# A change to a kernel

A Trainium2 kernel in Tile for eight cores. Each change is traced through the code before it is run; then its result is given, and at the end why.

## The inputs

From the reference program:

~~~python
D_MODEL = 2048
BATCH = 1
SEQ = 512
DEPTH = 1
CHUNK = 64
N_BRANCH = 4
BRANCH_W = D_MODEL // 4
GMLP_BLOCK = 128
GMLP_GROUPS = 4
GMLP_GW = BRANCH_W // GMLP_GROUPS
HEAD_DIM = 64
N_Q_HEADS = BRANCH_W // HEAD_DIM
N_KV_HEADS = 2
Q_PER_KV = N_Q_HEADS // N_KV_HEADS
WINDOW = 128
WIN_CHUNKS = WINDOW // CHUNK
POOL_WINDOWS = (2, 4, 8, 16)
POOL_GROUPS = 4
POOL_GW = BRANCH_W // POOL_GROUPS
POOL_OUT_GW = D_MODEL // POOL_GROUPS
CONV_W = 31
D_FF = -(-8 * D_MODEL // (3 * 256)) * 256
IN_A = 2 * BRANCH_W
IN_B_Q = N_Q_HEADS * HEAD_DIM
IN_B_KV = N_KV_HEADS * HEAD_DIM
IN_B = IN_B_Q + 2 * IN_B_KV
IN_C = BRANCH_W
IN_D = 2 * BRANCH_W
D_IN = IN_A + IN_B + IN_C + IN_D
NEG = float(np.finfo(np.float32).min)
kernel_name = "hybrid_gated_parallel_mixers_chunk_causal"
_drawn_inputs = setup_float32
def setup_float32(seed: int = 0) -> dict:
    key = jax.random.key(0)
    ks = jax.random.split(key, 32)
    L, D = DEPTH, D_MODEL
    def nrm(k, shape, scale):
        return jax.random.normal(k, shape, jnp.float32) * scale
    def gain(k, shape):
        return 1.0 + nrm(k, shape, 0.05)
    return {
        "x": nrm(ks[0], (BATCH, SEQ, D), 1.0),
        "norm_mix_pre": gain(ks[1], (L, D)),
        "norm_mix_post": gain(ks[2], (L, D)),
        "norm_ffn_pre": gain(ks[3], (L, D)),
        "norm_ffn_post": gain(ks[4], (L, D)),
        "w_in": nrm(ks[5], (L, D, D_IN), D ** -0.5),
        "a_vnorm_g": gain(ks[6], (L, BRANCH_W)),
        "a_vnorm_b": nrm(ks[7], (L, BRANCH_W), 0.02),
        "a_w_s": nrm(ks[8], (L, GMLP_GROUPS, GMLP_BLOCK, GMLP_BLOCK), GMLP_BLOCK ** -0.5),
        "a_b_s": gain(ks[9], (L, GMLP_GROUPS, GMLP_BLOCK)),
        "a_w_out": nrm(ks[10], (L, BRANCH_W, D), BRANCH_W ** -0.5),
        "b_sinks": nrm(ks[11], (L, N_Q_HEADS), 0.5),
        "b_w_out": nrm(ks[12], (L, BRANCH_W, D), BRANCH_W ** -0.5),
        "c_w_map": nrm(ks[13], (L, POOL_GROUPS, POOL_GW, POOL_OUT_GW), POOL_GW ** -0.5),
        "c_scale": gain(ks[14], (L, D)),
        "d_w_dw": nrm(ks[15], (L, CONV_W, BRANCH_W), CONV_W ** -0.5),
        "d_b_dw": nrm(ks[16], (L, BRANCH_W), 0.02),
        "d_ln_g": gain(ks[17], (L, BRANCH_W)),
        "d_ln_b": nrm(ks[18], (L, BRANCH_W), 0.02),
        "d_w_out": nrm(ks[19], (L, BRANCH_W, D), BRANCH_W ** -0.5),
        "w_gate": nrm(ks[20], (L, N_BRANCH, D, D), D ** -0.5),
        "b_gate": nrm(ks[21], (L, N_BRANCH, D), 0.02),
        "w_o": nrm(ks[22], (L, D, D), D ** -0.5),
        "w_ffn_in": nrm(ks[23], (L, D, 2 * D_FF), D ** -0.5),
        "w_ffn_out": nrm(ks[24], (L, D_FF, D), D_FF ** -0.5),
    }
def setup_float32(seed=0):
    import zlib
    import numpy as np
    out = dict(_drawn_inputs(seed))
    spreads = {}
    factors = {'a_vnorm_g': 3.343,
     'a_vnorm_b': 8.0,
     'a_b_s': 3.03,
     'b_sinks': 8.0,
     'd_b_dw': 3.766,
     'd_ln_g': 2.732,
     'd_ln_b': 8.0,
     'b_gate': 8.0}
    for name, (base, spread) in spreads.items():
        noise = np.random.default_rng([zlib.crc32(name.encode()), seed]).standard_normal(out[name].shape)
        drawn = base * np.exp(spread * noise) if base else spread * noise
        out[name] = __import__('jax').numpy.asarray(drawn.astype(out[name].dtype))
    for name, factor in factors.items():
        out[name] = (out[name] * factor).astype(out[name].dtype)
    return out
def setup_inputs():
    return {k: jnp.asarray(v).astype(jnp.bfloat16) for k, v in setup_float32(0).items()}
~~~

## The kernel

This version passes the check below.

~~~python
import ml_dtypes
import numpy as np
import concourse.bass as bass
from concourse import mybir
AX = ("core_a", "core_b", "hbm")
G = [list(range(8))]
BF = mybir.dt.bfloat16
F32 = mybir.dt.float32
ACT = mybir.ActivationFunctionType
ALU = mybir.AluOpType
X = mybir.AxisListType.X
D = 2048
KB = 1024
def input_shard_spec():
    last = (None, None, AX)
    return {
        "w_in": last, "w_gate": (None, None, None, AX), "b_gate": last,
        "a_w_out": last, "b_w_out": last, "d_w_out": last, "w_o": last, "w_ffn_out": last,
        "c_scale": (None, AX), "norm_mix_post": (None, AX),
        "norm_ffn_pre": (None, AX), "norm_ffn_post": (None, AX),
    }
def _tables():
    band = np.zeros((8, 128, 4, 64), np.float32)
    for pid in range(8):
        for g, w in enumerate((2, 4, 8, 16)):
            for t in range(64):
                T = pid * 64 + t
                cnt = min(T + 1, w)
                for s in range(T - cnt + 1, T + 1):
                    row = s - pid * 64 if s >= pid * 64 else 64 + s - (pid - 1) * 64
                    band[pid, row, g, t] += 1.0 / cnt
                band[pid, t, g, t] -= 1.0
    par = np.ones((8, 128, 1), np.float32)
    par[0::2, 64:] = 0.0
    mask = np.zeros((8, 1, 4, 64), np.float32)
    mask[0] = -1e30
    return band.astype(ml_dtypes.bfloat16), par, mask.astype(ml_dtypes.bfloat16)
def kernel(tc, ins, outs):
    nc = tc.nc
    out = outs[0]
    I = ins
    pid = nc.sync.partition_id()
    pid_pe = nc.tensor.partition_id()
    band_np, par_np, mask_np = _tables()
    band_d = nc.inline_tensor(band_np)
    par_d = nc.inline_tensor(par_np)
    mask_d = nc.inline_tensor(mask_np)
    id_d = nc.inline_tensor(np.eye(128, dtype=np.float32).astype(ml_dtypes.bfloat16))
    import contextlib
    with contextlib.ExitStack() as st:
        P = st.enter_context(tc.sbuf_pool(name="sb", bufs=1))
        PP = st.enter_context(tc.tile_pool(name="ps", bufs=1, space=bass.MemoryType.PSUM))
        st.enter_context(tc.manual_schedule())
        def T(name, shape, dt, off):
            return P.tile(shape, dt, name=name, tag=name, offset=off)
        class Arena:
            def __init__(self, lo, hi):
                self.o, self.hi = lo, hi
            def __call__(self, name, shape, dt):
                n = int(np.prod(shape[1:])) * (2 if dt == BF else 4)
                t = T(name, shape, dt, self.o)
                self.o += (n + 31) // 32 * 32
                assert self.o <= self.hi, (name, self.o, self.hi)
                return t
        def ps_mm():
            return PP.tile([128, 512], F32, name="mm", tag="mm", bufs=4)
        def ps_mx():
            return PP.tile([128, 512], F32, name="mx", tag="mx", bufs=2)
        def ps_tr32():
            return PP.tile([128, 512], F32, name="tr32", tag="tr", bufs=2)
        def ps_tr():
            return PP.tile([128, 1024], BF, name="tr", tag="tr", bufs=2)
        V, S_, PL, PE, SP = nc.vector, nc.scalar, nc.gpsimd, nc.tensor, nc.sync
        r0 = Arena(0, 45 * KB)
        xt = [r0(f"xt{i}", [128, D], BF) for i in range(2)]
        r0.o = 24 * KB
        w_in = r0("w_in", [128, 16, 416], BF)
        zh = r0("zh", [128, 8, 416], BF)
        hT = T("hT", [128, 16, 256], BF, 45 * KB)
        h1 = T("h1", [128, 2, 16, 128], BF, 53 * KB)
        hx = T("hx", [128, 2, 2, 128], BF, 102 * KB)
        vro = T("vro", [2, 128], BF, 103 * KB + 128)
        gow = T("gow", [128, 2], F32, 103 * KB + 384)
        sto = T("sto", [128, 2], F32, 103 * KB)
        sti = T("sti", [128, 8, 2], F32, 103 * KB + 64)
        wg = T("wg", [128, 4, 16, 256], BF, 61 * KB)
        sg = T("sg", [128, 4, 2, 512], BF, 94 * KB)
        mo1 = T("mo1", [128, 8, 64], BF, 102 * KB)
        mo2 = T("mo2", [128, 8, 64], BF, 103 * KB)
        sq = T("sq", [128, D], BF, 104 * KB)
        mT1 = T("mT1", [128, 8, 8, 64], BF, 104 * KB)
        mT2 = T("mT2", [128, 8, 8, 64], BF, 112 * KB)
        mx = Arena(120 * KB, 144 * KB)
        dg = [T(f"dg{i}", [128, 31, 128], BF, o) for i, o in enumerate((144 * KB, 152 * KB, 160 * KB + 512))]
        prod = T("prod", [128, 31, 64], F32, 178688)
        acc = T("acc", [128, 64], F32, 186624)
        rest = Arena(160 * KB + 512, 191 * KB)
        wo = rest("wo", [128, 16, 256], BF)
        wp = rest("wp", [128, 3, 4, 256], BF)
        yg_off = rest.o
        assert yg_off == 178688, yg_off
        yg = rest("yg", [128, 4, 256], F32)
        x1 = rest("x1", [128, 4, 256], F32)
        wc = rest("wc", [128, 256], BF)
        csc = rest("csc", [128, 256], BF)
        xs = rest("xs", [128, 4, 256], BF)
        ident = rest("ident", [128, 128], BF)
        vr = rest("vr", [16, 128], BF)
        vr2 = rest("vr2", [64, 128], BF)
        vT = rest("vT", [128, 48], F32)
        gpo = rest("gpo", [128, 256], BF)
        gfo = rest("gfo", [128, 256], BF)
        half = rest("half", [128, 2], F32)
        eps = rest("eps", [128, 1], F32)
        fnc = rest("fnc", [1, 16], BF)
        fnf = rest("fnf", [1, 8], F32)
        dmy = rest("dmy", [1, 8], F32)
        sm = rest("sm", [128, 96], F32)
        onr = rest("onr", [1, 128], BF)
        wrm = T("wrm", [128, 512], BF, 111 * KB)
        zsb = T("zsb", [64, 9, 416], BF, 112 * KB)
        dq = [T(f"dq{i}", [128, 128], BF, 110 * KB + 256 * i) for i in range(4)]
        rb = T("rb", [128, 512], BF, 108 * KB)
        aw = mx("aw", [64, 4, 128], BF)
        band = mx("band", [128, 4, 64], BF)
        vg = mx("vg", [128, 512], BF)
        vb = mx("vb", [128, 512], BF)
        snk = mx("snk", [128, 4], BF)
        wdw = mx("wdw", [31, 512], BF)
        par = mx("par", [128, 1], F32)
        mrow = mx("mrow", [1, 256], BF)
        bsr = mx("bsr", [64, 4], BF)
        wdT = mx("wdT", [128, 4, 31], BF)
        kv = mx("kv", [128, 4, 2, 64], BF)
        qb = mx("qb", [128, 4, 2, 64], BF)
        wsT = mx("wsT", [128, 4, 64], BF)
        smc = [0]
        def small(n, name):
            t = sm[:, smc[0]:smc[0] + n]
            smc[0] += n
            assert smc[0] <= 96
            return t
        def rsqrt(dst, src, n, scale, eps):
            V.tensor_scalar(dst, src, scale, eps, ALU.mult, ALU.add)
            PL.tensor_tensor(dst, dst, half[0:dst.shape[0], 0:n], ALU.pow)
        class Exchange:
            def __init__(self, *outs_, n):
                self.cm = tc.collective(replica_groups=G, shared_outs=list(outs_), sems=n)
                self.cc = self.cm.__enter__()
                self.n, self.i = n, 0
            def send(self, *pairs, pat="R p f -> S p R f", kw="repeat"):
                cc, inc, sem = self.cc, 0, self.cc.sems[self.i]
                self.i += 1
                for d, s_ in pairs:
                    inc += cc.remote_dma_broadcast_einops(d, s_, remote_sem=sem, **{kw: pat})
                cc.wait_inc(sem, inc, acquire=[d for d, _ in pairs])
                if self.i == self.n:
                    self.cm.__exit__(None, None, None)
        xin = I["x"]
        w_in_v = I["w_in"][0, :, :].rearrange("(k p) c -> p k c", p=128)
        def load_x(t, c=slice(0, D)):
            SP.dma_start(out=xt[t][:, c], in_=xin[0, t * 128:(t + 1) * 128, c])
        def load_xs(t):
            SP.dma_start(out=xs[:, t:t + 2, :],
                         in_=xin[0, t * 128:(t + 2) * 128, bass.ds(pid * 256, 256)].rearrange("(t p) c -> p t c", p=128))
        def load_win(q):
            SP.dma_start(out=w_in[:, 4 * q:4 * q + 4, :], in_=w_in_v[:, 4 * q:4 * q + 4, :])
        nc.scalar.dma_start(out=ident[:], in_=id_d[:, :])
        nc.scalar.dma_start(out=vr[0:16, :], in_=I["norm_mix_pre"][0, :].rearrange("(k p) -> k p", p=128))
        nc.scalar.dma_start(out=wdw[:], in_=I["d_w_dw"][0, :, :])
        V.memset(wrm[:], 1.0)
        V.memset(dmy[:], 0.0)
        S_.activation(dmy[:], dmy[:], ACT.Sqrt)
        V.memset(half[:], -0.5)
        V.memset(eps[:], 1e-6)
        V.memset(vr2[:], 0.0)
        V.memset(zsb[:, 0, :], 0.0)
        V.memset(onr[:], 1.0)
        PL.memset(qb[:], 0.0)
        exz = Exchange(h1[:], sti[:], zh[:], n=4)
        load_x(0, slice(0, 1024))
        load_x(0, slice(1024, 2048))
        load_win(0)
        load_x(1, slice(0, 1024))
        load_x(1, slice(1024, 2048))
        load_xs(2)
        SP.dma_start(out=vro[:], in_=I["norm_mix_pre"][0, bass.ds(pid * 256, 256)].rearrange("(k p) -> k p", p=128))
        load_win(1)
        load_win(2)
        load_win(3)
        p0 = (pid % 2) * 64
        def load_gate(b, q):
            SP.dma_start(out=wg[:, b, 8 * q:8 * q + 8, :],
                         in_=I["w_gate"][0, b, 1024 * q:1024 * q + 1024, :].rearrange("(k p) c -> p k c", p=128))
        tiny = [
            (vr2[18:26, :], I["b_gate"][0, :, :].rearrange("b (k p) -> (b k) p", p=128)),
            (vr2[16:18, :], I["norm_ffn_pre"][0, :].rearrange("(k p) -> k p", p=128)),
            (vr2[26:30, :], I["d_b_dw"][0, :].rearrange("(k p) -> k p", p=128)),
            (vr2[34:38, :], I["d_ln_g"][0, :].rearrange("(k p) -> k p", p=128)),
            (vr2[38:42, :], I["d_ln_b"][0, :].rearrange("(k p) -> k p", p=128)),
            (aw[:, :, 0:64], I["a_w_s"][0, :, bass.ds(p0, 64), bass.ds(p0, 64)].rearrange("g i j -> i g j")),
            (aw[:, :, 64:128], I["a_w_s"][0, :, bass.ds(p0, 64), 0:64].rearrange("g i j -> i g j")),
            (par[:], par_d[bass.ds(pid, 1), :, :].rearrange("o p c -> (o p) c")),
        ]
        for d, s_ in tiny:
            SP.dma_start(out=d, in_=s_)
        def fence(ap):
            SP.dma_start(out=fnc[0:1, 0:8], in_=ap)
        gT = vT[:, 0:16]
        r4 = small(4, "r4")
        ss4 = small(4, "ss4")
        def sqs(t):
            S_.activation(sq[:], xt[t][:], ACT.Square, accum_out=ss4[:, t:t + 1])
        def ms(t):
            V.tensor_scalar(ss4[:, t:t + 2], ss4[:, t:t + 2], 1.0 / D, 1e-6, ALU.mult, ALU.add)
            S_.activation(ss4[:, t:t + 2], ss4[:, t:t + 2], ACT.Sqrt)
        def rinv(t):
            V.reciprocal(r4[:, t:t + 2], ss4[:, t:t + 2])
            for u in range(t, t + 2):
                V.tensor_scalar(dq[u][:], ident[:], r4[:, u:u + 1], None, ALU.mult)
        def rbc(hf):
            rbp = ps_tr32()
            for t in range(2):
                PE.matmul(rbp[:, t * 128:t * 128 + 128], wrm[:, 0:128], dq[2 * hf + t][:], start=True, stop=True)
            V.tensor_copy(rb[:, hf * 256:hf * 256 + 256], rbp[:, 0:256])
        def hscale(k0, k1):
            hv = hT[:, k0:k1, :]
            V.tensor_tensor(hv, hv, rb[:, 0:256].unsqueeze(1).to_broadcast([128, k1 - k0, 256]), ALU.mult)
        def hscale1(t):
            hv = h1[:, t - 2, :, :]
            V.tensor_tensor(hv, hv, rb[:, t * 128:t * 128 + 128].unsqueeze(1).to_broadcast([128, 16, 128]), ALU.mult)
        def own():
            tr = ps_tr()
            PE.transpose(tr[0:128, 0:2], vro[0:2, :], ident[0:2, 0:2])
            V.tensor_copy(gow[:], tr[:, 0:2])
            tp = ps_tr32()
            for t in range(2):
                for kk in range(2):
                    o = (2 * t + kk) * 128
                    PE.matmul(tp[:, o:o + 128], xs[:, 2 + t, kk * 128:kk * 128 + 128], ident[:], start=True, stop=True)
            return tp
        def own_send(tp):
            for t in range(2):
                V.tensor_tensor(hx[:, t, :, :], tp[:, t * 256:t * 256 + 256].rearrange("p (k t) -> p k t", k=2),
                                gow[:].unsqueeze(2).to_broadcast([128, 2, 128]), ALU.mult)
                S_.activation(sq[:, 0:256], xs[:, 2 + t, :], ACT.Square, accum_out=sto[:, t:t + 1])
                exz.send((h1[:, t, :, :].rearrange("p (r k) t -> p r (k t)", k=2), hx[:, t, :, :].rearrange("p k t -> p (k t)")))
            exz.send((sti[:], sto[:]))
        def xpose(t, mid=None):
            for q in range(4):
                tp = ps_mm()
                for j in range(4):
                    k = q * 4 + j
                    PE.matmul(tp[:, j * 128:(j + 1) * 128], xt[t][:, k * 128:(k + 1) * 128],
                              ident[:], start=True, stop=True)
                if q == 0 and mid:
                    mid()
                V.tensor_tensor(hT[:, q * 4:q * 4 + 4, t * 128:(t + 1) * 128],
                                tp[:].rearrange("p (k t) -> p k t", k=4),
                                gT[:, q * 4:q * 4 + 4].unsqueeze(2).to_broadcast([128, 4, 128]), ALU.mult)
        zps = {}
        def zproj(t, ks=range(16)):
            if 0 in ks:
                zps[t] = ps_mx() if t < 2 else ps_mm()
            zp = zps[t]
            for k in ks:
                PE.matmul(zp[:, 0:416], hT[:, k, t * 128:(t + 1) * 128] if t < 2 else h1[:, t - 2, k, :], w_in[:, k, :], start=(k == 0), stop=(k == 15))
            if 15 not in ks:
                return
            S_.activation(zsb[:, 1 + 2 * t, :], zp[0:64, 0:416], ACT.Identity, scale=r4[0:64, t:t + 1])
            S_.activation(zsb[:, 2 + 2 * t, :], zp[64:128, 0:416], ACT.Identity, scale=r4[64:128, t:t + 1])
        def diag(g, eng, k0=0, k1=31):
            n = k1 - k0
            eng.tensor_tensor(dg[g][:, k0:k1, :], ident[:].unsqueeze(1).to_broadcast([128, n, 128]),
                              wdT[:, g, k0:k1].unsqueeze(2).to_broadcast([128, n, 128]), ALU.mult)
        wps = ps_mx()
        def warm(n):
            for _ in range(n):
                PE.matmul(wps[:], wrm[:, 0:128], wrm[:], start=True, stop=True)
        warm(6)
        def g_prep():
            tr = ps_tr()
            PE.transpose(tr[0:128, 0:16], vr[0:16, :], ident[0:16, 0:16])
            V.tensor_copy(gT, tr[:, 0:16])
        def conv_prep():
            tr = ps_tr()
            for g in range(4):
                PE.transpose(tr[:, g * 32:g * 32 + 31], wdw[:, g * 128:(g + 1) * 128], ident[0:31, 0:31])
            V.tensor_scalar(wdT[:], tr[:, 0:128].rearrange("p (g k) -> p g k", g=4)[:, :, 0:31], 0.5, None, ALU.mult)
            diag(0, PL)
        def vec_prep():
            tr = ps_tr()
            PE.transpose(tr[0:128, 0:64], vr2[0:64, :], ident[0:64, 0:64])
            V.tensor_copy(vT[:, 16:48], tr[:, 16:48])
            V.tensor_scalar(vT[:, 18:26], vT[:, 18:26], 0.5, None, ALU.mult)
            tr = ps_tr()
            for g in range(4):
                PE.transpose(tr[:, g * 64:g * 64 + 64], aw[:, g, :], ident[0:64, 0:64])
            V.tensor_scalar(wsT[:], tr[:, 0:256].rearrange("p (g i) -> p g i", g=4), par[:, 0:1], None, ALU.mult)
        sqs(0)
        sqs(1)
        xpose(0, g_prep)
        conv_prep()
        zproj(0, range(4))
        warm(1)
        xpose(1)
        tp = own()
        zproj(1, range(4))
        zproj(0, range(4, 8))
        own_send(tp)
        SP.dma_start(out=fnf[0:1, 0:2], in_=sto[0:1, 0:2])
        for i in range(4):
            load_gate((0, 2)[i // 2], i % 2)
        load_xs(0)
        for d, s_ in (
            (mrow[:], mask_d[bass.ds(pid, 1), :, :, :].rearrange("o p g t -> (o p) (g t)")),
            (bsr[:], I["a_b_s"][0, :, bass.ds(p0, 64)].rearrange("g i -> i g")),
            (band[:], band_d[bass.ds(pid, 1), :, :, :].rearrange("o p g t -> (o p) g t")),
        ):
            SP.dma_start(out=d, in_=s_)
        SP.dma_start(out=wp[:, 0, :, :], in_=I["a_w_out"][0, :, :].rearrange("(k p) c -> p k c", p=128))
        diag(1, PL)
        ms(0)
        diag(2, V, 0, 12)
        rinv(0)
        diag(2, V, 12, 24)
        zproj(1, range(4, 8))
        zproj(0, range(8, 12))
        zproj(1, range(8, 12))
        zproj(0, range(12, 16))
        zproj(1, range(12, 16))
        rbc(0)
        V.tensor_reduce(ss4[:, 2:4], sti[:].rearrange("p r s -> p s r"), X, ALU.add)
        ms(2)
        hscale(0, 8)
        rinv(2)
        zproj(2)
        hscale(8, 16)
        zproj(3, range(8))
        vec_prep()
        diag(2, V, 24, 31)
        zproj(3, range(8, 16))
        rbc(1)
        hscale1(2)
        hscale1(3)
        S_.activation(dmy[:], dmy[:], ACT.Gelu)
        exz.send((zh[0:64, :, :], zsb[:, 1:9, :]), (zh[64:128, :, :], zsb[:, 0:8, :]), pat="R P S F -> S P R F", kw="rearrange")
        def gate_gen():
            pend = []
            for hf in range(2):
                hs = slice(hf * 256, hf * 256 + 256)
                for b in (0, 2, 1, 3):
                    for ct in range(2):
                        ps = ps_mm()
                        for k in range(16):
                            PE.matmul(ps[:, 0:256], wg[:, b, k, ct * 128:(ct + 1) * 128],
                                      hT[:, k, :] if hf == 0 else h1[:, :, k, :], start=(k == 0), stop=(k == 15))
                            if k == 7 and pend:
                                pend.pop()()
                            if k < 15:
                                yield
                        def ev(ps=ps, b=b, ct=ct, hs=hs):
                            c = 18 + b * 2 + ct
                            S_.activation(sg[:, b, ct, hs], ps[:, 0:256], ACT.Tanh, scale=0.5, bias=vT[:, c:c + 1])
                        pend.append(ev)
                        yield
            while pend:
                pend.pop()()
        gg = gate_gen()
        filled = [0]
        def fill(n=10 ** 6):
            for _ in range(n):
                filled[0] += 1
                if next(gg, "end") == "end":
                    break
        fence(zh[0:1, 0, 0:8])
        SP.dma_start(out=vg[:], in_=I["a_vnorm_g"][0, :].partition_broadcast(128))
        SP.dma_start(out=vb[:], in_=I["a_vnorm_b"][0, :].partition_broadcast(128))
        for i in range(2):
            SP.dma_start(out=snk[64 * i:64 * i + 64, :],
                         in_=I["b_sinks"][0, :].rearrange("(p two) -> two p", two=2)[i, :].partition_broadcast(64))
        for i in range(2):
            load_gate(1, i)
        for i, nm in ((1, "b_w_out"), (2, "d_w_out")):
            SP.dma_start(out=wp[:, i, :, :], in_=I[nm][0, :, :].rearrange("(k p) c -> p k c", p=128))
        SP.dma_start(out=wc[:], in_=I["c_w_map"][0, bass.ds(pid // 2, 1), :, bass.ds((pid % 2) * 256, 256)].rearrange("o p c -> (o p) c"))
        SP.dma_start(out=csc[:], in_=I["c_scale"][0, :].partition_broadcast(128))
        for i in range(2):
            load_gate(3, i)
        wfa = [T(f"wfa{q}", [128, 4, 768], BF, q * 6 * KB) for q in range(4)]
        wfb = [T(f"wfb{q}", [128, 4, 640], BF, 24 * KB + q * 5 * KB) for q in range(4)]
        wf = I["w_ffn_in"]
        def load_cols(dst, q, c0, n, src):
            SP.dma_start(out=dst[q][:, :, c0:c0 + n],
                         in_=wf[0, 512 * q:512 * q + 512, bass.ds(pid * 704 + src, n)].rearrange("(k p) c -> p k c", p=128))
        def load_wfa(i):
            load_cols(wfa, i // 2, 384 * (i % 2), 384, 5632 * (i % 2))
        def load_wfb(q):
            load_cols(wfb, q, 0, 320, 384)
            load_cols(wfb, q, 320, 64, 5632 + 640)
            load_cols(wfb, q, 384, 256, 5632 + 384)
        z = zh[:].rearrange("p r c -> p (r c)")
        fill(34)
        th = mx("th", [128, 512], BF)
        S_.activation(th[:], z[:, 2816:3328], ACT.Tanh, scale=0.5)
        ga = mx("ga", [128, 1024], BF)
        S_.activation(ga[:, 512:1024], z[:, 512:1024], ACT.Gelu)
        S_.activation(ga[0:64, 0:512], z[0:64, 0:512], ACT.Gelu)
        S_.activation(dmy[:], dmy[:], ACT.Exp)
        PL.tensor_copy(kv[:], z[:, 1536:1792].rearrange("p (a d) -> p a d", a=4).unsqueeze(2).to_broadcast([128, 4, 2, 64]))
        tr = ps_tr()
        for p in range(4):
            PE.transpose(tr[:, p * 64:p * 64 + 64], z[0:64, 1024 + p * 128:1152 + p * 128], ident[0:64, 0:64])
        for hh in range(2):
            V.tensor_copy(qb[64 * hh:64 * hh + 64, :, hh, :], tr[64 * hh:64 * hh + 64, 0:256].rearrange("p (g i) -> p g i", g=4))
        cp = ps_mx()
        for g in range(4):
            PE.matmul(cp[:, g * 64:g * 64 + 64], z[:, 1792 + g * 128:1920 + g * 128], band[:, g, :], start=True, stop=True)
        V.scalar_tensor_tensor(th[:], th[:], 1.0, z[:, 2304:2816], ALU.add, ALU.mult)
        fill(3)
        kT = mx("kT", [128, 2, 128], BF)
        tr = ps_tr()
        for v in range(2):
            PE.transpose(tr[:, v * 128:v * 128 + 128], kv[:, v, :, :].rearrange("p a d -> p (a d)"), ident[:])
        V.tensor_copy(kT[:], tr[:, 0:256].rearrange("p (v j) -> p v j", v=2))
        fill(6)
        tr = ps_tr()
        for g in range(4):
            PE.transpose(tr[:, g * 128:g * 128 + 128], th[:, g * 128:(g + 1) * 128], ident[:])
        yT = mx("yT", [128, 4, 128], BF)
        t4 = tr[:, 0:512].rearrange("p (g t) -> p g t", g=4)
        V.tensor_copy(yT[:, :, 0:64], t4[:, :, 64:128])
        V.tensor_copy(yT[:, :, 64:128], t4[:, :, 0:64])
        yw = yT[:, 3, 34:65]
        def taps(a, b):
            w = bass.AP(yw.tensor, yw.offset + a, [yw.ap[0], (1, b - a), (1, 64)])
            PL.tensor_tensor(prod[:, a:b, :], w, wdT[:, 3, a:b].unsqueeze(2).to_broadcast([128, b - a, 64]), ALU.mult)
        taps(16, 31)
        bst = mx("bst", [128, 6], F32)
        V.bn_stats(bst[:], ga[:, 512:1024])
        mv = mx("mv", [128, 2], F32)
        V.bn_aggr(mv[:], bst[:])
        rs = small(1, "rs")
        rsqrt(rs, mv[:, 1:2], 1, 1.0, 1e-5)
        taps(0, 16)
        PL.tensor_tensor(prod[:, 0:15, :], prod[:, 0:15, :], prod[:, 16:31, :], ALU.add)
        fill(2)
        sc = ps_mx()
        for p in range(4):
            PE.matmul(sc[:, p * 128:(p + 1) * 128], qb[:, p, :, :].rearrange("p a d -> p (a d)"), kT[:, p // 2, :], start=(p == 0), stop=False)
        PE.matmul(sc[:].rearrange("p (a j) -> p a j", a=4)[:, :, 64:128], onr[:], mrow[:].rearrange("p (a j) -> p a j", a=4), start=False, stop=True)
        mxx = small(4, "mxx")
        V.tensor_reduce(mxx, sc[:].rearrange("p (a j) -> p a j", a=4), X, ALU.max)
        V.scalar_tensor_tensor(mxx, mxx, 0.125, snk[:], ALU.mult, ALU.max)
        nmx = small(4, "nmx")
        V.tensor_scalar(nmx, mxx, -1.0, None, ALU.mult)
        esk = small(4, "esk")
        V.tensor_tensor(esk, snk[:], nmx, ALU.add)
        sme = small(4, "sme")
        scs = mx("scs", [128, 4, 128], F32)
        for p in range(4):
            S_.activation(scs[:, p, :], sc[:, p * 128:(p + 1) * 128], ACT.Exp, scale=0.125, bias=nmx[:, p:p + 1], accum_out=sme[:, p:p + 1])
        S_.activation(esk, esk, ACT.Exp)
        V.tensor_copy(mo1[:, 4:8, :], cp[:, 0:256].rearrange("p (g t) -> p g t", g=4))
        cvs = mx("cvs", [128, 4, 64], BF)
        bsd = mx("bsd", [64, 6], F32)
        for gp in range(2):
            cvp = ps_mm()
            for g in range(2 * gp, min(2 * gp + 2, 3)):
                o = (g % 2) * 64
                for k in range(31):
                    PE.matmul(cvp[:, o:o + 64], dg[g][:, k, :], yT[:, g, 34 + k:98 + k], start=(k == 0), stop=(k == 30))
            for g in range(2 * gp, min(2 * gp + 2, 3)):
                o = (g % 2) * 64
                S_.activation(cvs[:, g, :], cvp[:, o:o + 64], ACT.Identity, bias=vT[:, 26 + g:27 + g])
        mA = T("mA", [128, 8, 2, 512], BF, 144 * KB)
        exm = Exchange(mT1[:], mT2[:], mA[:], n=3)
        S_.activation(dmy[:], dmy[:], ACT.Silu)
        fill(4)
        vn = mx("vn", [128, 512], BF)
        V.tensor_scalar(vn[:], ga[:, 512:1024], mv[:, 0:1], rs, ALU.subtract, ALU.mult)
        V.tensor_tensor(vn[:], vn[:], vg[:], ALU.mult)
        V.tensor_tensor(vn[:], vn[:], vb[:], ALU.add)
        V.tensor_tensor(sme, sme, esk, ALU.add)
        V.reciprocal(sme, sme)
        pb = mx("pb", [128, 4, 128], BF)
        V.tensor_tensor(pb[:], scs[:], sme.unsqueeze(2).to_broadcast([128, 4, 128]), ALU.mult)
        fill(3)
        sv = ps_mx()
        for g in range(4):
            gs = slice(g * 128, (g + 1) * 128)
            PE.matmul(sv[0:64, gs], wsT[:, g, :], vn[:, gs], start=True, stop=True)
        fill(3)
        tr = ps_tr()
        for p in range(4):
            PE.transpose(tr[:, p * 128:p * 128 + 128], pb[:, p, :], ident[:])
        pT = mx("pT", [128, 4, 128], BF)
        S_.copy(pT[:], tr[:, 0:512].rearrange("p (a j) -> p a j", a=4))
        gm = mx("gm", [64, 512], BF)
        for g in range(4):
            gs = slice(g * 128, (g + 1) * 128)
            V.scalar_tensor_tensor(gm[:, gs], sv[0:64, gs], bsr[:, g:g + 1], ga[0:64, gs], ALU.add, ALU.mult)
        V.tensor_reduce(acc[:], prod[:, 0:16, :].rearrange("p k t -> p t k"), X, ALU.add)
        V.tensor_scalar(cvs[:, 3, :], acc[:], vT[:, 29:30], None, ALU.add)
        fill(7)
        op = ps_mx()
        for v in range(2):
            PE.matmul(op[:, v * 256:(v + 1) * 256], kv[:, 2 + v, :, :].rearrange("p a d -> p (a d)"),
                      pT[:, 2 * v:2 * v + 2, :].rearrange("p a j -> p (a j)"), start=True, stop=True)
        tr = ps_tr()
        for g in range(4):
            PE.transpose(tr[:, g * 64:g * 64 + 64], gm[:, g * 128:(g + 1) * 128], ident[0:64, 0:64])
        V.tensor_copy(mo1[:, 0:4, :], tr[:, 0:256].rearrange("p (g i) -> p g i", g=4))
        exm.send((mT1[:].rearrange("p r b t -> p r (b t)"), mo1[:].rearrange("p b t -> p (b t)")))
        o4 = op[:].rearrange("p (a h q) -> p a h q", a=4, h=2)
        for hh in range(2):
            V.tensor_copy(mo2[64 * hh:64 * hh + 64, 0:4, :], o4[64 * hh:64 * hh + 64, :, hh, :])
        fill(8)
        trd = ps_tr()
        for g in range(4):
            PE.transpose(trd[0:64, g * 128:g * 128 + 128], cvs[:, g, :], ident[:])
        V.bn_stats(bsd[:], trd[0:64, 0:512])
        mvd = mx("mvd", [64, 2], F32)
        V.bn_aggr(mvd[:], bsd[:])
        rd = small(1, "rd")[0:64, :]
        rsqrt(rd, mvd[:, 1:2], 1, 1.0, 1e-5)
        yn = mx("yn", [64, 512], BF)
        V.tensor_scalar(yn[:], trd[0:64, 0:512], mvd[:, 0:1], rd, ALU.subtract, ALU.mult)
        fill(24)
        tr = ps_tr()
        for g in range(4):
            PE.transpose(tr[:, g * 64:g * 64 + 64], yn[:, g * 128:(g + 1) * 128], ident[0:64, 0:64])
        for g in range(4):
            S_.activation(mo2[:, 4 + g, :], tr[:, g * 64:g * 64 + 64], ACT.Silu, scale=vT[:, 34 + g:35 + g], bias=vT[:, 38 + g:39 + g])
        exm.send((mT2[:].rearrange("p r b t -> p r (b t)"), mo2[:].rearrange("p b t -> p (b t)")))
        fence(mo2[0:1, 7, 0:8])
        SP.dma_start(out=wo[:], in_=I["w_o"][0, :, :].rearrange("(k p) c -> p k c", p=128))
        SP.dma_start(out=gpo[:], in_=I["norm_mix_post"][0, :].partition_broadcast(128))
        SP.dma_start(out=gfo[:], in_=I["norm_ffn_post"][0, :].partition_broadcast(128))
        load_wfa(0)
        stt = [T(f"stt{i}", [128, 2, 4], F32, 142 * KB + 512 + 64 * i) for i in range(2)]
        fill(max(0, 138 - filled[0]))
        mo = T("mo", [128, 2, 512], BF, 102 * KB)
        gt = [T(f"gt{i}", [128, 4, 256], BF, 120 * KB + 2048 * i) for i in range(2)]
        scr = T("scr", [128, 2, 256], F32, 124 * KB)
        for t in range(4):
            V.scalar_tensor_tensor(scr[:, 0, :], xs[:, t, :], 1.0, xs[:, t, :], ALU.mult, ALU.mult, accum_out=stt[t // 2][:, t % 2, 3:4])
        V.tensor_tensor(wc[:], wc[:], csc[:], ALU.mult)
        cidx = pid_pe // 2
        def proj(hf):
            hs = slice(hf * 256, hf * 256 + 256)
            rs_ = slice(4 * hf, 4 * hf + 4)
            for pr in range(2):
                for ct in range(2):
                    cs = slice(ct * 128, ct * 128 + 128)
                    ps = ps_mm()
                    for i in range(2):
                        pv = ps[:, i * 256:i * 256 + 256]
                        if pr == 0 and i == 1:
                            PE.matmul(pv, wc[:, cs], mT1[:, rs_, bass.ds(cidx + 4, 1), :].rearrange("p r o t -> p r (o t)"), start=True, stop=True)
                        else:
                            mT_, base, wi = ((mT1, 0, 0), None, (mT2, 0, 1), (mT2, 4, 2))[pr * 2 + i]
                            for k in range(4):
                                PE.matmul(pv, wp[:, wi, k, cs], mT_[:, rs_, base + k, :], start=(k == 0), stop=(k == 3))
                    sgv = sg[:, :, ct, hs].rearrange("p (i two) c -> p two i c", two=2)[:, pr, :, :]
                    V.scalar_tensor_tensor(gt[ct][:, 2 * pr:2 * pr + 2, :], sgv, 1.0, ps[:].rearrange("p (i c) -> p i c", i=2), ALU.add, ALU.mult)
            for ct in range(2):
                V.tensor_tensor(gt[ct][:, 0:2, :], gt[ct][:, 0:2, :], gt[ct][:, 2:4, :], ALU.add)
                V.tensor_tensor(mo[:, ct, hs], gt[ct][:, 0, :], gt[ct][:, 1, :], ALU.add)
        def ag_m(hf):
            hs = slice(hf * 256, hf * 256 + 256)
            (exm, ex3 and ex3[0])[hf].send((mA[:, :, :, hs], mo[:, :, hs]), pat="R p c f -> S p R c f")
        ho = T("ho", [128, 2, 512], BF, 126 * KB)
        h2T = [T(f"h2T{i}", [128, 8, 2, 256], BF, (130 * KB, 104 * KB)[i]) for i in range(2)]
        sta = [T(f"sta{i}", [128, 8, 2, 4], F32, 142 * KB + 512 + 128 + 256 * i) for i in range(2)]
        h2 = T("h2", [128, 2, 256], BF, 128 * KB)
        ex3, ex4, ex5 = [], [], []
        def wo_mm(hf):
            stf, saf = stt[hf], sta[hf]
            for u in range(2):
                t = hf * 2 + u
                ps = ps_mm()
                pv = ps[:, 0:256]
                for k in range(16):
                    PE.matmul(pv, mA[:, k // 2, k % 2, t * 128:(t + 1) * 128], wo[:, k, :], start=(k == 0), stop=(k == 15))
                S_.activation(scr[:, 0, :], pv, ACT.Square, scale=0.5, accum_out=stf[:, u, 0:1])
                V.scalar_tensor_tensor(yg[:, t, :], pv, 0.5, gpo[:], ALU.mult, ALU.mult)
                V.scalar_tensor_tensor(scr[:, 1, :], yg[:, t, :], 1.0, xs[:, t, :], ALU.mult, ALU.mult, accum_out=stf[:, u, 1:2])
                S_.activation(scr[:, 0, :], yg[:, t, :], ACT.Square, accum_out=stf[:, u, 2:3])
            ex3[0].send((saf[:].rearrange("p r u s -> p r (u s)"), stf[:].rearrange("p u s -> p (u s)")))
        def h2_norm(hf):
            saf = sta[hf]
            tot = small(8, "tot")
            V.tensor_reduce(tot, saf[:].rearrange("p r u s -> p (u s) r"), X, ALU.add)
            t2 = tot.rearrange("p (u s) -> p u s", u=2)
            r1 = small(2, "r1")
            rsqrt(r1, t2[:, :, 0], 2, 1.0 / D, 1e-6)
            ssq = small(2, "ssq")
            V.tensor_tensor(ssq, t2[:, :, 2], r1, ALU.mult)
            V.scalar_tensor_tensor(ssq, t2[:, :, 1], 2.0, ssq, ALU.mult, ALU.add)
            V.tensor_tensor(ssq, ssq, r1, ALU.mult)
            V.tensor_tensor(ssq, ssq, t2[:, :, 3], ALU.add)
            V.tensor_scalar(ssq, ssq, 0.0, None, ALU.max)
            r2 = small(2, "r2")
            rsqrt(r2, ssq, 2, 1.0 / D, 1e-6)
            for u in range(2):
                t = hf * 2 + u
                V.scalar_tensor_tensor(x1[:, t, :], yg[:, t, :], r1[:, u:u + 1], xs[:, t, :], ALU.mult, ALU.add)
            for u in range(2):
                V.tensor_scalar(h2[:, u, :], x1[:, hf * 2 + u, :], r2[:, u:u + 1], None, ALU.mult)
        def h2_pose(hf):
            hs = slice(hf * 256, hf * 256 + 256)
            tr = ps_tr()
            for c in range(2):
                for u in range(2):
                    PE.transpose(tr[:, (c * 2 + u) * 128:(c * 2 + u + 1) * 128], h2[:, u, c * 128:(c + 1) * 128], ident[:])
            for c in range(2):
                V.tensor_scalar(ho[:, c, hs], tr[:, c * 256:c * 256 + 256], vT[:, 16 + c:17 + c], None, ALU.mult)
            (ex3, ex4)[hf][0].send((h2T[hf][:], ho[:, :, hs]), pat="R p c f -> S p R c f")
        aA = [T(f"aA{i}", [128, 8, 3, 256], BF, 45 * KB + i * 12 * KB) for i in range(2)]
        aB = [T(f"aB{i}", [128, 8, 2, 256], BF, 69 * KB + i * 8 * KB) for i in range(2)]
        aH = [T(f"aH{i}", [128, 9, 256], BF, 85 * KB + i * 4608) for i in range(2)]
        ao = [T(f"ao{i}", [128, 6, 256], BF, 94 * KB + 3072 * i) for i in range(2)]
        sl_ = [T(f"sil{i}", [128, 256], F32, 100 * KB + 1024 * i) for i in range(2)]
        def ffn_in(hf, js):
            def mm(w, c0):
                ps = ps_mm()
                for k in range(16):
                    PE.matmul(ps[:, 0:256], w[k // 4][:, k % 4, c0:c0 + 128], h2T[hf][:, k // 2, k % 2, :], start=(k == 0), stop=(k == 15))
                return ps
            for j in js:
                si = sl_[j % 2]
                if j < 5:
                    w, g0, u0 = (wfa, j * 128, 384 + j * 128) if j < 3 else (wfb, (j - 3) * 128, 384 + (j - 3) * 128)
                    pg = mm(w, g0)
                    S_.activation(si[:], pg[:, 0:256], ACT.Silu)
                    pu = mm(w, u0)
                    V.tensor_tensor(ao[hf][:, j, :], si[:], pu[:, 0:256], ALU.mult)
                else:
                    pg = mm(wfb, 256)
                    S_.activation(si[64:128, :], pg[0:64, 0:256], ACT.Silu)
                    V.tensor_tensor(ao[hf][64:128, 5, :], si[64:128, :], pg[64:128, 0:256], ALU.mult)
        def ag_a(hf):
            ex4[0].send((aA[hf][:].rearrange("p r c f -> p r (c f)"), ao[hf][:, 0:3, :].rearrange("p c f -> p (c f)")))
        def ag_b(hf):
            ex4[0].send((aH[hf][64:128, 0:8, :], ao[hf][64:128, 5, :]), (aH[hf][0:64, 1:9, :], ao[hf][64:128, 5, :]),
                      (aB[hf][:].rearrange("p r c f -> p r (c f)"), ao[hf][:, 3:5, :].rearrange("p c f -> p (c f)")))
        wfo = T("wfo", [128, 8, 5, 256], BF, 120 * KB)
        wfh = T("wfh", [128, 4, 256], BF, 142 * KB + 512)
        wfo_v = I["w_ffn_out"][0, :, :]
        def load_wfo(rs_):
            for rr in rs_:
                SP.dma_start(out=wfo[:, rr, :, :], in_=wfo_v[rr * 704:rr * 704 + 640, :].rearrange("(j p) c -> p j c", p=128))
        f_ = T("f_", [128, 4, 256], F32, 0)
        fo = T("fo", [128, 4, 256], BF, 4 * KB)
        og = T("og", [128, 4, 8, 256], BF, 6 * KB)
        st4 = T("st4", [128, 4, 8], F32, 22 * KB)
        sa4 = T("sa4", [128, 4, 8, 1], F32, 23 * KB)
        scf = T("scf", [128, 256], F32, 24 * KB)
        pvs = {}
        def ffn_out(t):
            hf, us = t // 2, slice((t % 2) * 128, (t % 2) * 128 + 128)
            ps = ps_mm()
            pv = ps[:, 0:256]
            n = 0
            for j in range(3):
                for rr in range(8):
                    PE.matmul(pv, aA[hf][:, rr, j, us], wfo[:, rr, j, :], start=(n == 0), stop=False)
                    n += 1
            for q in range(4):
                PE.matmul(pv, aH[hf][:, 2 * q + 1, us], wfh[:, q, :], start=False, stop=False)
            for j in range(3, 5):
                for rr in range(8):
                    PE.matmul(pv, aB[hf][:, rr, j - 3, us], wfo[:, rr, j, :], start=False, stop=(j == 4 and rr == 7))
            pvs[t] = pv
        def ffn_ev(t):
            pv = pvs[t]
            S_.activation(scf[:], pv, ACT.Square, accum_out=st4[:, t, 0:1])
            V.tensor_tensor(f_[:, t, :], pv, gfo[:], ALU.mult)
            ex5[0].send((sa4[:, t, :, :], st4[:, t, 0:1]))
        def fin(t):
            ts = slice(t * 128, (t + 1) * 128)
            q3 = small(1, "q3")
            V.tensor_reduce(q3, sa4[:, t, :, 0], X, ALU.add)
            r3 = small(1, "r3")
            if t < 3:
                rsqrt(r3, q3, 1, 1.0 / D, 1e-6)
            else:
                S_.activation(q3, q3, ACT.Sqrt, scale=1.0 / D, bias=eps[:, 0:1])
                V.reciprocal(r3, q3)
            V.scalar_tensor_tensor(fo[:, t, :], f_[:, t, :], r3, x1[:, t, :], ALU.mult, ALU.add)
            if t < 3:
                ex5[0].send((og[:, t, :, :], fo[:, t, :]))
                step = 128 if t < 2 else 32
                for p in range(0, 128, step):
                    SP.dma_start(out=out[0, t * 128 + p:t * 128 + p + step, :].rearrange("p (r c) -> p r c", r=8),
                                 in_=og[p:p + step, t, :, :])
                return
            for p in range(0, 128, 32):
                ex5[0].send((og[p:p + 32, t, :, :], fo[p:p + 32, t, :]))
                SP.dma_start(out=out[0, t * 128 + p:t * 128 + p + 32, :].rearrange("p (r c) -> p r c", r=8),
                             in_=og[p:p + 32, t, :, :])
        proj(0)
        ag_m(0)
        ex3.append(Exchange(mA[:, :, :, 256:512], sta[0][:], h2T[0][:], sta[1][:], n=4))
        fence(mo[0:1, 1, 0:8])
        for i in range(1, 6):
            load_wfa(i)
        fill(45)
        wo_mm(0)
        SP.dma_start(out=fnf[0:1, 0:4], in_=sta[0][0:1, 0, 0, :])
        for i in range(6, 8):
            load_wfa(i)
        fill(24)
        h2_norm(0)
        fill(24)
        h2_pose(0)
        fence(h2T[0][0:1, 0, 0, 0:8])
        load_wfb(0)
        load_wfb(1)
        fill()
        proj(1)
        ag_m(1)
        fence(mA[0:1, 0, 0, 256:264])
        load_wfb(2)
        load_wfb(3)
        ffn_in(0, (0, 1))
        wo_mm(1)
        ex4.append(Exchange(h2T[1][:], aA[0][:], aH[0][:], aB[0][:], aA[1][:], aH[1][:], aB[1][:], n=5))
        h2_norm(1)
        load_wfo(range(8))
        for q in range(2):
            SP.dma_start(out=wfh[64 * q:64 * q + 64, :, :],
                         in_=wfo_v.rearrange("(r two x) c -> two x r c", two=2, x=704)[q, 640:704, :, :])
        ffn_in(0, (2, 5))
        h2_pose(1)
        ag_a(0)
        ffn_in(0, (3, 4))
        ag_b(0)
        ffn_in(1, (0, 1, 2))
        ag_a(1)
        ffn_in(1, (5, 3, 4))
        ag_b(1)
        ex5.append(Exchange(sa4[:], og[:], n=11))
        ffn_out(0)
        ffn_ev(0)
        for t in range(1, 4):
            if t == 3:
                S_.activation(dmy[:], dmy[:], ACT.Sqrt)
            ffn_out(t)
            fin(t - 1)
            ffn_ev(t)
        fin(3)
~~~

## The check

Each version is built for the chip and then run in the instruction-level simulator with its race detector on. The run must end, and the outputs must be finite and agree with the reference within bounds. A version can fail by a data race, a semaphore race, a deadlock, NaN or inf, wrong values, a read of memory that it has not written, or a refusal by the build. The simulator fills memory that was never written with NaN and refuses most reads of bytes that still belong to an earlier tile. Tile gives a tile its slot at its first write; tiles of one tag take their slots in the order in which the code first writes them, while other ready work may be reordered; a deadlock over slots is found when the kernel is built.

## Change 1, to the kernel above

~~~diff
--- before.py
+++ after.py
@@ -91,9 +91,9 @@
         mT1 = T("mT1", [128, 8, 8, 64], BF, 104 * KB)
         mT2 = T("mT2", [128, 8, 8, 64], BF, 112 * KB)
         mx = Arena(120 * KB, 144 * KB)
-        dg = [T(f"dg{i}", [128, 31, 128], BF, o) for i, o in enumerate((144 * KB, 152 * KB, 160 * KB + 512))]
-        prod = T("prod", [128, 31, 64], F32, 178688)
-        acc = T("acc", [128, 64], F32, 186624)
+        dg = [T(f"dg{i}", [128, 31, 128], BF, o) for i, o in enumerate((144 * KB, 152 * KB))]
+        prod = {g: T(f"prod{g}", [128, 31, 64], F32, o) for g, o in ((2, 160 * KB + 512), (3, 178688))}
+        acc = T("acc", [128, 2, 64], F32, 186624)
         rest = Arena(160 * KB + 512, 191 * KB)
         wo = rest("wo", [128, 16, 256], BF)
         wp = rest("wp", [128, 3, 4, 256], BF)
@@ -321,9 +321,7 @@
         SP.dma_start(out=wp[:, 0, :, :], in_=I["a_w_out"][0, :, :].rearrange("(k p) c -> p k c", p=128))
         diag(1, PL)
         ms(0)
-        diag(2, V, 0, 12)
         rinv(0)
-        diag(2, V, 12, 24)
         zproj(1, range(4, 8))
         zproj(0, range(8, 12))
         zproj(1, range(8, 12))
@@ -338,7 +336,6 @@
         hscale(8, 16)
         zproj(3, range(8))
         vec_prep()
-        diag(2, V, 24, 31)
         zproj(3, range(8, 16))
         rbc(1)
         hscale1(2)
@@ -400,7 +397,7 @@
             load_cols(wfb, q, 320, 64, 5632 + 640)
             load_cols(wfb, q, 384, 256, 5632 + 384)
         z = zh[:].rearrange("p r c -> p (r c)")
-        fill(34)
+        fill(33)
         th = mx("th", [128, 512], BF)
         S_.activation(th[:], z[:, 2816:3328], ACT.Tanh, scale=0.5)
         ga = mx("ga", [128, 1024], BF)
@@ -431,19 +428,22 @@
         t4 = tr[:, 0:512].rearrange("p (g t) -> p g t", g=4)
         V.tensor_copy(yT[:, :, 0:64], t4[:, :, 64:128])
         V.tensor_copy(yT[:, :, 64:128], t4[:, :, 0:64])
-        yw = yT[:, 3, 34:65]
-        def taps(a, b):
-            w = bass.AP(yw.tensor, yw.offset + a, [yw.ap[0], (1, b - a), (1, 64)])
-            PL.tensor_tensor(prod[:, a:b, :], w, wdT[:, 3, a:b].unsqueeze(2).to_broadcast([128, b - a, 64]), ALU.mult)
-        taps(16, 31)
+        def taps(eng, g, a, b):
+            w = yT[:, g, 34 + a:35 + a]
+            w = bass.AP(w.tensor, w.offset, [w.ap[0], (1, b - a), (1, 64)])
+            eng.tensor_tensor(prod[g][:, a:b, :], w, wdT[:, g, a:b].unsqueeze(2).to_broadcast([128, b - a, 64]), ALU.mult)
+        def tap_sum(g, n):
+            V.tensor_reduce(acc[:, g - 2, :], prod[g][:, 0:n, :].rearrange("p k t -> p t k"), X, ALU.add)
+            V.tensor_scalar(cvs[:, g, :], acc[:, g - 2, :], vT[:, 26 + g:27 + g], None, ALU.add)
+        taps(PL, 3, 16, 31)
         bst = mx("bst", [128, 6], F32)
         V.bn_stats(bst[:], ga[:, 512:1024])
         mv = mx("mv", [128, 2], F32)
         V.bn_aggr(mv[:], bst[:])
         rs = small(1, "rs")
         rsqrt(rs, mv[:, 1:2], 1, 1.0, 1e-5)
-        taps(0, 16)
-        PL.tensor_tensor(prod[:, 0:15, :], prod[:, 0:15, :], prod[:, 16:31, :], ALU.add)
+        taps(PL, 3, 0, 16)
+        taps(PL, 2, 0, 16)
         fill(2)
         sc = ps_mx()
         for p in range(4):
@@ -464,15 +464,13 @@
         V.tensor_copy(mo1[:, 4:8, :], cp[:, 0:256].rearrange("p (g t) -> p g t", g=4))
         cvs = mx("cvs", [128, 4, 64], BF)
         bsd = mx("bsd", [64, 6], F32)
-        for gp in range(2):
-            cvp = ps_mm()
-            for g in range(2 * gp, min(2 * gp + 2, 3)):
-                o = (g % 2) * 64
-                for k in range(31):
-                    PE.matmul(cvp[:, o:o + 64], dg[g][:, k, :], yT[:, g, 34 + k:98 + k], start=(k == 0), stop=(k == 30))
-            for g in range(2 * gp, min(2 * gp + 2, 3)):
-                o = (g % 2) * 64
-                S_.activation(cvs[:, g, :], cvp[:, o:o + 64], ACT.Identity, bias=vT[:, 26 + g:27 + g])
+        cvp = ps_mm()
+        for g in range(2):
+            o = g * 64
+            for k in range(31):
+                PE.matmul(cvp[:, o:o + 64], dg[g][:, k, :], yT[:, g, 34 + k:98 + k], start=(k == 0), stop=(k == 30))
+        for g in range(2):
+            S_.activation(cvs[:, g, :], cvp[:, g * 64:g * 64 + 64], ACT.Identity, bias=vT[:, 26 + g:27 + g])
         mA = T("mA", [128, 8, 2, 512], BF, 144 * KB)
         exm = Exchange(mT1[:], mT2[:], mA[:], n=3)
         S_.activation(dmy[:], dmy[:], ACT.Silu)
@@ -485,6 +483,8 @@
         V.reciprocal(sme, sme)
         pb = mx("pb", [128, 4, 128], BF)
         V.tensor_tensor(pb[:], scs[:], sme.unsqueeze(2).to_broadcast([128, 4, 128]), ALU.mult)
+        taps(V, 2, 16, 31)
+        PL.tensor_tensor(prod[2][:, 0:15, :], prod[2][:, 0:15, :], prod[2][:, 16:31, :], ALU.add)
         fill(3)
         sv = ps_mx()
         for g in range(4):
@@ -500,8 +500,7 @@
         for g in range(4):
             gs = slice(g * 128, (g + 1) * 128)
             V.scalar_tensor_tensor(gm[:, gs], sv[0:64, gs], bsr[:, g:g + 1], ga[0:64, gs], ALU.add, ALU.mult)
-        V.tensor_reduce(acc[:], prod[:, 0:16, :].rearrange("p k t -> p t k"), X, ALU.add)
-        V.tensor_scalar(cvs[:, 3, :], acc[:], vT[:, 29:30], None, ALU.add)
+        tap_sum(3, 31)
         fill(7)
         op = ps_mx()
         for v in range(2):
@@ -510,12 +509,13 @@
         tr = ps_tr()
         for g in range(4):
             PE.transpose(tr[:, g * 64:g * 64 + 64], gm[:, g * 128:(g + 1) * 128], ident[0:64, 0:64])
-        V.tensor_copy(mo1[:, 0:4, :], tr[:, 0:256].rearrange("p (g i) -> p g i", g=4))
+        S_.copy(mo1[:, 0:4, :], tr[:, 0:256].rearrange("p (g i) -> p g i", g=4))
         exm.send((mT1[:].rearrange("p r b t -> p r (b t)"), mo1[:].rearrange("p b t -> p (b t)")))
         o4 = op[:].rearrange("p (a h q) -> p a h q", a=4, h=2)
         for hh in range(2):
-            V.tensor_copy(mo2[64 * hh:64 * hh + 64, 0:4, :], o4[64 * hh:64 * hh + 64, :, hh, :])
-        fill(8)
+            S_.copy(mo2[64 * hh:64 * hh + 64, 0:4, :], o4[64 * hh:64 * hh + 64, :, hh, :])
+        tap_sum(2, 16)
+        fill(30)
         trd = ps_tr()
         for g in range(4):
             PE.transpose(trd[0:64, g * 128:g * 128 + 128], cvs[:, g, :], ident[:])
@@ -539,7 +539,7 @@
         SP.dma_start(out=gfo[:], in_=I["norm_ffn_post"][0, :].partition_broadcast(128))
         load_wfa(0)
         stt = [T(f"stt{i}", [128, 2, 4], F32, 142 * KB + 512 + 64 * i) for i in range(2)]
-        fill(max(0, 138 - filled[0]))
+        fill(max(0, 146 - filled[0]))
         mo = T("mo", [128, 2, 512], BF, 102 * KB)
         gt = [T(f"gt{i}", [128, 4, 256], BF, 120 * KB + 2048 * i) for i in range(2)]
         scr = T("scr", [128, 2, 256], F32, 124 * KB)
~~~

### Trace

1. Hunks in diff order.
 - h1: `dg` drops its third tile. `prod` becomes two tiles, `prod[2]` at 160 KB+512 and `prod[3]` at 178688. `acc` grows from [128,64] to [128,2,64] F32 at 186624.
 - h2, h3: the three `diag(2, V, ...)` calls go.
 - h4: `fill(34)` becomes `fill(33)`.
 - h5: `taps` takes engine and group, and `tap_sum` is new. Group 3 loses its Pool fold, and group 2 gains Pool taps 0..15.
 - h6: the conv matmuls cover groups 0 and 1 only, with one `mm` tile.
 - h7: V computes taps 16..30 of group 2, then Pool folds them.
 - h8: `tap_sum(3, 31)` replaces the reduce of 16 taps.
 - h9: the `mo1` and `mo2` PSUM copies move to ScalarE, `tap_sum(2, 16)` is added, and `fill(8)` becomes `fill(30)`.
 - h10: the fill target goes from 138 to 146.

2. h1, bytes per partition. `prod[2]` starts at 164352 and takes 31·64·4 = 7936, ending at 172288. `dg[2]` had the same range. `prod[3]` runs 178688..186624. `acc` is now 2·64·4 = 512 bytes, 186624..187136; it was 256 bytes, ending at 186880.

3. The `rest` arena over those bytes: `wo` 164352..172544, `wp` (3·4·256·2 = 6144) to 178688, `yg` (4096) to 182784, `x1` (4096) to 186880, `wc` (512) 186880..187392, `csc` from 187392. So `prod[2]` lies wholly under `wo`, `prod[3]` under `yg` and `x1`, and `acc[:, 0, :]` under the last 256 bytes of `x1`. `acc[:, 1, :]`, at 186880..187136, lies on the first half of `wc`. The old `acc` stopped exactly where `wc` begins.

4. Does `prod[2]` against `wo` hold? `wo` is first written by the SP DMA after `fence(mo2[0:1, 7, 0:8])`. `prod[2]` is last read by `tap_sum(2, 16)`, earlier in the code, and its `cvs` result leads through `trd` and `yn` to `mo2`. The order is prod then wo, so this overlap closes. `wp` starts at 172544, past 172288.

5. Does `prod[3]` and the `x1` part of `acc` hold? `yg` is first written in `wo_mm(0)` and `x1` in `h2_norm(0)`, both later than `tap_sum`. These close too.

6. Does `acc` against `wc` hold? `wc` is first written by `SP.dma_start(out=wc[:], in_=I["c_w_map"]...)`, placed after `fence(zh[0:1, 0, 0:8])` and before `fill(33)`. `acc` is first written in `tap_sum(3, 31)`, after the `gm` loop. So `wc` takes its bytes first, and `acc` must wait for `wc` to be released. The release of a tile depends on all its accessors. Those of `wc` include `V.tensor_tensor(wc[:], wc[:], csc[:], ALU.mult)` and `PE.matmul(pv, wc[:, cs], mT1[...])` in both `proj(0)` and `proj(1)`.

7. Can those readers run before the `acc` write? Code order on VectorE under `tc.manual_schedule()`: `tap_sum(3, 31)` first, and `V.tensor_tensor(wc...)` well after. VectorE is strict FIFO by the Trainium skill's tensor engine page. The reduce into `acc[:, 1, :]` is held for the release of `wc`, while the multiply on `wc` stands behind that reduce on the same queue. `proj` also needs `mT2`, whose send needs `mo2`, which needs `cvs[:, 3, :]`, produced from `acc`. This is a cycle on two paths: acc waits for wc, wc waits for proj, proj waits for mT2, mT2 waits for cvs, cvs waits for acc.

8. Could `acc` take its slot before `wc`? The `wc` DMA is on the SP queue after the `zh` fence, and `tap_sum` lies later in code. Even with the reverse order, `acc` is one tile, kept until `tap_sum(2, 16)` has read it. That order would be harmless, but the printed order puts the `wc` DMA first under a manual schedule. If the overlap were not tracked at all, the sums would overwrite pool weights. The kernel's many fixed-offset overlaps show tiles handing bytes over by release, so the cycle is the stronger reading.

9. h5 indices. The window starts at 34+a and has b−a taps of 64 elements. For a=16, b=31 the last element is 34+30+63 = 127, inside `yT`'s 128. For a=0 it starts at 34. `wdT[:, g, a:b]` is written by `conv_prep`. `yT` comes from `V.tensor_copy`. Pool touches SBUF only.

10. h5 and h7 sums. Group 3: taps 0..15 and 16..30 are both written, and 31 products are reduced. Group 2: Pool writes 0..15, V writes 16..30, the fold adds 16..30 onto 0..14, and the reduce over 16 counts tap 15 once. The bias column 26+g gives 28 and 29, as needed. The arithmetic is right.

11. h6. The loop now runs 2 groups with offsets 0 and 64, and each group is finished before the next starts in the bank. `start=True` on group 1 clears only bits of the finished group 0, so its data stays. No use of `dg[2]` is left: `diag(2...)` is gone everywhere.

12. h9. ScalarE may read PSUM, by the Trainium skill's PSUM page, and writes bf16 to SBUF, where no narrow-write rule applies. `cvs` is filled for all four groups before `trd`: 0 and 1 by ScalarE, 3 and 2 by the two `tap_sum` calls.

13. h4 and h10. One gate group is 16 yields. At 146 yields, nine groups are complete and the tenth has two matmuls. `proj(0)` reads `sg` for half 0, groups 0..7, and the eighth evacuation is emitted at yield 136. Group 8's evacuation is pending on ScalarE, so two `mm` slots may be held while `proj` cycles through the other two. That can proceed because VectorE evacuates each `proj` tile. Nothing fails here.

14. Weighing. The arithmetic, operands and PSUM use hold. The fault is the doubled `acc`, which runs 256 bytes into the live `wc` and asks for bytes whose release lies behind it on VectorE and through the mT2 exchange. It is met on every schedule that keeps the code order. The forecast is a slot deadlock found at build, with corrupted pool weights as the lesser alternative.

Verdict before the run: it deadlocks (chance of passing: 3 in 100).

### Result

The version deadlocked.

~~~text
concourse.bass_interp.DeadlockException: Deadlock detected!
Tile acc_132 (needed by I-654, InstTensorReduce from kernel.py::436) is waiting for a slot of tag 'acc' (without tag= or offset=, a tile's tag is its name) of pool 'sb' (bufs=1); live tiles on the bytes of that tag's free slots: wc_137.
If tiles on the same bytes must be live at the same time, give one of them other bytes, for example with offset= or a larger ring window.
Core 0, ins I-655, InstTensorScalarPtr from kernel.py::437 deadlocked waiting for instruction I-654, InstTensorReduce from kernel.py::436 to complete in instruction I-655
Core 0, ins I-677, InstTensorReduce from kernel.py::436 deadlocked waiting for instruction I-655, InstTensorScalarPtr from kernel.py::437 to start in instruction I-677
Core 0, ins I-678, InstTensorScalarPtr from kernel.py::437 deadlocked waiting for instruction I-677, InstTensorReduce from kernel.py::436 to complete in instruction I-678
Core 0, ins I-716, InstMatmult from kernel.py::521 deadlocked waiting for instruction I-678, InstTensorScalarPtr from kernel.py::437 to complete in instruction I-716
Core 0, ins I-717, InstMatmult from kernel.py::521 deadlocked waiting for instruction I-655, InstTensorScalarPtr from kernel.py::437 to complete in instruction I-717
Core 0, ins I-717, InstMatmult from kernel.py::521 deadlocked waiting for instruction I-716, InstMatmult from kernel.py::521 to start in instruction I-717
Core 0, ins I-718, InstBNStats from kernel.py::522 deadlocked waiting for instruction I-717, InstMatmult from kernel.py::521 to complete in instruction I-718
Core 0, ins I-718, InstBNStats from kernel.py::522 deadlocked waiting for instruction I-716, InstMatmult from kernel.py::521 to complete in instruction I-718
Core 0, ins I-718, InstBNStats from kernel.py::522 deadlocked waiting for instruction I-678, InstTensorScalarPtr from kernel.py::437 to start in instruction I-718
Core 0, ins I-720, InstBNStatsAggregate from kernel.py::524 deadlocked wai
~~~

## Trying a fix

Step 6 found it: `acc_132`, first written by I-654, the reduce in `tap_sum(3, 31)`, waits for the live `wc_137`, whose readers come later. The repair must keep both sums within the 256 bytes below 186880; VectorE uses them one after the other, so one buffer serves both.

~~~diff
--- before.py
+++ after.py
@@ -94,5 +94,5 @@
         dg = [T(f"dg{i}", [128, 31, 128], BF, o) for i, o in enumerate((144 * KB, 152 * KB))]
         prod = {g: T(f"prod{g}", [128, 31, 64], F32, o) for g, o in ((2, 160 * KB + 512), (3, 178688))}
-        acc = T("acc", [128, 2, 64], F32, 186624)
+        acc = T("acc", [128, 64], F32, 186624)
         rest = Arena(160 * KB + 512, 191 * KB)
         wo = rest("wo", [128, 16, 256], BF)
@@ -434,6 +434,6 @@
             eng.tensor_tensor(prod[g][:, a:b, :], w, wdT[:, g, a:b].unsqueeze(2).to_broadcast([128, b - a, 64]), ALU.mult)
         def tap_sum(g, n):
-            V.tensor_reduce(acc[:, g - 2, :], prod[g][:, 0:n, :].rearrange("p k t -> p t k"), X, ALU.add)
-            V.tensor_scalar(cvs[:, g, :], acc[:, g - 2, :], vT[:, 26 + g:27 + g], None, ALU.add)
+            V.tensor_reduce(acc[:], prod[g][:, 0:n, :].rearrange("p k t -> p t k"), X, ALU.add)
+            V.tensor_scalar(cvs[:, g, :], acc[:], vT[:, 26 + g:27 + g], None, ALU.add)
         taps(PL, 3, 16, 31)
         bst = mx("bst", [128, 6], F32)
~~~

`acc` now ends at 186880, where `wc` begins, and overlaps only `x1`, first written later in `h2_norm(0)`. Reuse adds one write after a read on VectorE, which Tile orders. A hidden risk is the fill target of 146: gate groups 8 and 9 hold two `mm` slots during `proj(0)`, but VectorE empties the other two in turn. `prod[2]` is read before `wo` arrives. A pass is likely. Chance of passing: 88 in 100.

The patched version passed the check.

The patched version passed, which confirms the wait on `wc`; it was not run on a chip. The patch cures the fault and gives up nothing of the change: the second reduce already followed the first sum on VectorE. "must keep both sums within the 256 bytes below 186880" is too narrow: bytes 172288..172544, between `prod[2]` and `wp`, would also hold one sum. No run tested the change's hunks singly.

## Why change 1 failed

Tiles at fixed offsets that overlap take their bytes in the program order of their first writes, each waiting for the last use of the tiles written earlier on its bytes. The message shows such a wait, of `acc_132` for the live `wc_137`. Before the change, `acc` ended where `wc` begins and shared bytes with `x1` alone, which is first written after the sum is read, so no wait of `acc` ran backwards.

On a chip. The build stops while the instructions are being ordered, so no program exists and nothing reaches a chip.

The trace in hindsight. The forecast was right. Steps 3, 6 and 7 decided it, and the runs bear them out: the failing run showed the wait, and the patched version passed once `acc` ended at 186880. The path through `mT2` in step 7 holds by queue order on TensorE, since the `wc` matmuls themselves read `mT1`. The doubt in step 8, whether `acc` might take the bytes first or go untracked, is settled: `wc` was live. The count in step 13 holds: in `gate_gen` the pending evacuation runs after the matmul with k == 7 and before that yield, so the eighth comes on the way to yield 8·16+8 = 136. Step 13 is wrong only in placing group 8's evacuation on ScalarE: at yield 146 it still stands in `pend`, and `fill(45)` emits it after `proj(0)`, so its slot is held throughout. The pass agrees that the two held `mm` slots do not block `proj(0)`.

To carry over. When a tile at a fixed offset grows, compare its new end in bytes with the start of each tile that it may now reach. Where such a tile is first written earlier in the code, check whether any of its uses depends on the grown tile.
